# Prologue rework: on-chip broadcast of the input norm gain, warm-up matmul placement, gate-weight loading and scratch reuse

A Trainium2 kernel in Tile, reviewed for correctness before it was run.

## The reference

~~~python
import jax, jax.numpy as jnp
from jax import lax
import numpy as np
D_MODEL = 1024
BATCH = 1
SEQ = 512
DEPTH = 1
FOX_HEADS = 8
FOX_HEAD_DIM = 64
FOX_WIDTH = FOX_HEADS * FOX_HEAD_DIM
FOX_Q_BLOCK = 128
MOBA_HEADS = 8
MOBA_HEAD_DIM = 64
MOBA_WIDTH = MOBA_HEADS * MOBA_HEAD_DIM
MOBA_BLOCK = 256
MOBA_TOPK = 3
MOBA_Q_CHUNK = 16
MLSTM_HEADS = 4
MLSTM_QK_DIM = 64
MLSTM_V_DIM = 128
MLSTM_QK_WIDTH = MLSTM_HEADS * MLSTM_QK_DIM
MLSTM_V_WIDTH = MLSTM_HEADS * MLSTM_V_DIM
MLSTM_CHUNK = 64
MLSTM_CONV = 4
N_BRANCHES = 3
BRANCH_WIDTH = 512
RMS_EPS = 1e-6
NEG = -1e30
SPLIT_SIZES = (
    FOX_WIDTH, FOX_WIDTH, FOX_WIDTH, FOX_WIDTH, FOX_HEADS,
    MOBA_WIDTH, MOBA_WIDTH, MOBA_WIDTH, MOBA_WIDTH,
    2 * MLSTM_QK_WIDTH, MLSTM_V_WIDTH, MLSTM_V_WIDTH, MLSTM_V_WIDTH,
    MLSTM_HEADS, MLSTM_HEADS,
    N_BRANCHES * D_MODEL,
)
IN_WIDTH = int(sum(SPLIT_SIZES))
SPLIT_POINTS = tuple(int(v) for v in np.cumsum(SPLIT_SIZES)[:-1])
kernel_name = "hybrid_fox_moba_mlstm_gated_parallel"
def rms_norm(x, g):
    xf = x.astype(jnp.float32)
    y = xf * lax.rsqrt(jnp.mean(xf * xf, axis=-1, keepdims=True) + RMS_EPS)
    return (y * g.astype(jnp.float32)).astype(x.dtype)
def head_rms_norm(y, g, n_heads):
    b, s, w = y.shape
    yf = y.astype(jnp.float32).reshape(b, s, n_heads, w // n_heads)
    yf = yf * lax.rsqrt(jnp.mean(yf * yf, axis=-1, keepdims=True) + RMS_EPS)
    return (yf.reshape(b, s, w) * g.astype(jnp.float32)).astype(y.dtype)
def to_heads(t, n_heads):
    b, s, w = t.shape
    return t.reshape(b, s, n_heads, w // n_heads).transpose(0, 2, 1, 3)
def from_heads(t):
    b, h, s, d = t.shape
    return t.transpose(0, 2, 1, 3).reshape(b, s, h * d)
def alibi_slopes(n_heads):
    return 2.0 ** (-8.0 * (jnp.arange(n_heads, dtype=jnp.float32) + 1.0) / n_heads)
def causal_depthwise_conv(x, w):
    kw = w.shape[0]
    s = x.shape[1]
    xp = jnp.pad(x, ((0, 0), (kw - 1, 0), (0, 0)))
    return sum(xp[:, j:j + s] * w[j] for j in range(kw))
def forgetting_attention(q, k, v, log_f):
    b, h, s, d = q.shape
    nqb = s // FOX_Q_BLOCK
    scale = d ** -0.5
    c = jnp.cumsum(log_f, axis=-1)
    k_pos = jnp.arange(s)
    qb = q.reshape(b, h, nqb, FOX_Q_BLOCK, d).transpose(2, 0, 1, 3, 4)
    cb = c.reshape(b, h, nqb, FOX_Q_BLOCK).transpose(2, 0, 1, 3)
    q_pos = k_pos.reshape(nqb, FOX_Q_BLOCK)
    def one_block(args):
        q_blk, c_blk, pos = args
        logits = jnp.einsum('bhqd,bhkd->bhqk', q_blk, k).astype(jnp.float32) * scale
        logits = logits + c_blk[..., :, None] - c[..., None, :]
        logits = jnp.where(pos[:, None] >= k_pos[None, :], logits, NEG)
        p = jax.nn.softmax(logits, axis=-1)
        return jnp.einsum('bhqk,bhkd->bhqd', p.astype(v.dtype), v)
    out = lax.map(one_block, (qb, cb, q_pos))
    return out.transpose(1, 2, 0, 3, 4).reshape(b, h, s, d)
def moba_attention(q, k, v, slopes):
    b, h, s, d = q.shape
    scale = d ** -0.5
    nb = -(-s // MOBA_BLOCK)
    pad = nb * MOBA_BLOCK - s
    k_p = jnp.pad(k, ((0, 0), (0, 0), (0, pad), (0, 0)))
    v_p = jnp.pad(v, ((0, 0), (0, 0), (0, pad), (0, 0)))
    k_blocks = k_p.reshape(b, h, nb, MOBA_BLOCK, d)
    v_blocks = v_p.reshape(b, h, nb, MOBA_BLOCK, d)
    k_mean = jnp.mean(k_blocks.astype(jnp.float32), axis=3).astype(k.dtype)
    topk = min(MOBA_TOPK, nb)
    n_chunks = s // MOBA_Q_CHUNK
    qc = q.reshape(b, h, n_chunks, MOBA_Q_CHUNK, d).transpose(2, 0, 1, 3, 4)
    blk_ids = jnp.arange(nb)
    offs = jnp.arange(MOBA_BLOCK)
    bi = jnp.arange(b)[:, None, None, None]
    hi = jnp.arange(h)[None, :, None, None]
    m = slopes.astype(jnp.float32)
    def one_chunk(args):
        q_c, c_idx = args
        start = c_idx * MOBA_Q_CHUNK
        q_pos = start + jnp.arange(MOBA_Q_CHUNK)
        own = start // MOBA_BLOCK
        gate = jnp.einsum('bhqd,bhnd->bhqn', q_c, k_mean).astype(jnp.float32)
        gate = jnp.where(blk_ids < own, gate, NEG)
        _, sel = lax.top_k(gate, topk)
        sel_valid = jnp.arange(topk) < own
        k_sel = k_blocks[bi, hi, sel]
        v_sel = v_blocks[bi, hi, sel]
        sel_pos = sel[..., None] * MOBA_BLOCK + offs
        s_sel = jnp.einsum('bhqd,bhqnkd->bhqnk', q_c, k_sel).astype(jnp.float32) * scale
        dist_sel = (q_pos[:, None, None] - sel_pos).astype(jnp.float32)
        s_sel = s_sel - m[None, :, None, None, None] * dist_sel
        s_sel = jnp.where(sel_valid[:, None], s_sel, NEG)
        k_own = lax.dynamic_slice_in_dim(k_p, own * MOBA_BLOCK, MOBA_BLOCK, axis=2)
        v_own = lax.dynamic_slice_in_dim(v_p, own * MOBA_BLOCK, MOBA_BLOCK, axis=2)
        own_pos = own * MOBA_BLOCK + offs
        s_own = jnp.einsum('bhqd,bhkd->bhqk', q_c, k_own).astype(jnp.float32) * scale
        dist_own = (q_pos[:, None] - own_pos[None, :]).astype(jnp.float32)
        s_own = s_own - m[None, :, None, None] * dist_own
        s_own = jnp.where(dist_own >= 0, s_own, NEG)
        nsel = topk * MOBA_BLOCK
        logits = jnp.concatenate(
            [s_sel.reshape(b, h, MOBA_Q_CHUNK, nsel), s_own], axis=-1)
        p = jax.nn.softmax(logits, axis=-1).astype(v.dtype)
        p_sel = p[..., :nsel].reshape(b, h, MOBA_Q_CHUNK, topk, MOBA_BLOCK)
        p_own = p[..., nsel:]
        return (jnp.einsum('bhqnk,bhqnkd->bhqd', p_sel, v_sel)
                + jnp.einsum('bhqk,bhkd->bhqd', p_own, v_own))
    out = lax.map(one_chunk, (qc, jnp.arange(n_chunks)))
    return out.transpose(1, 2, 0, 3, 4).reshape(b, h, s, d)
def mlstm_chunkwise(q, k, v, log_i, log_f):
    b, h, s, dqk = q.shape
    dv = v.shape[-1]
    L = MLSTM_CHUNK
    nc = s // L
    k = k * (dqk ** -0.5)
    def chunks(t):
        return jnp.moveaxis(t.reshape(b, h, nc, L, *t.shape[3:]), 2, 0)
    xs = tuple(chunks(t) for t in (q, k, v, log_i, log_f))
    tri = jnp.tril(jnp.ones((L, L), dtype=bool))
    def step(carry, inp):
        C, n, m = carry
        q_t, k_t, v_t, li, lf = inp
        qf = q_t.astype(jnp.float32)
        kf = k_t.astype(jnp.float32)
        vf = v_t.astype(jnp.float32)
        bcum = jnp.cumsum(lf, axis=-1)
        d_intra = jnp.where(tri, bcum[..., :, None] - bcum[..., None, :] + li[..., None, :], NEG)
        d_inter = bcum + m[..., None]
        m_t = jnp.maximum(d_inter, jnp.max(d_intra, axis=-1))
        w_intra = jnp.exp(d_intra - m_t[..., None])
        w_inter = jnp.exp(d_inter - m_t)
        qk = jnp.einsum('bhtd,bhsd->bhts', qf, kf) * w_intra
        num = (jnp.einsum('bhts,bhsv->bhtv', qk, vf)
               + w_inter[..., None] * jnp.einsum('bhvd,bhtd->bhtv', C, qf))
        den = jnp.sum(qk, axis=-1) + w_inter * jnp.einsum('bhd,bhtd->bht', n, qf)
        h_t = num / jnp.maximum(jnp.abs(den), jnp.exp(-m_t))[..., None]
        b_last = bcum[..., -1]
        d_state = b_last[..., None] - bcum + li
        m_new = jnp.maximum(b_last + m, jnp.max(d_state, axis=-1))
        w_prev = jnp.exp(b_last + m - m_new)
        w_s = jnp.exp(d_state - m_new[..., None])
        C_new = w_prev[..., None, None] * C + jnp.einsum('bhs,bhsv,bhsd->bhvd', w_s, vf, kf)
        n_new = w_prev[..., None] * n + jnp.einsum('bhs,bhsd->bhd', w_s, kf)
        return (C_new, n_new, m_new), h_t
    init = (jnp.zeros((b, h, dv, dqk), jnp.float32),
            jnp.zeros((b, h, dqk), jnp.float32),
            jnp.zeros((b, h), jnp.float32))
    _, hs = lax.scan(step, init, xs)
    return jnp.moveaxis(hs, 0, 2).reshape(b, h, s, dv).astype(v.dtype)
def hybrid_layer(x, norm_g, w_in, fox_b_f, mlstm_conv_w, mlstm_b_i, mlstm_b_f,
                 mlstm_head_g, w_branch, w_out, slopes):
    b, s, _ = x.shape
    hn = rms_norm(x, norm_g)
    proj = jnp.einsum('bsd,dc->bsc', hn, w_in)
    (a_q, a_k, a_v, a_z, a_f, b_q, b_k, b_v, b_z,
     c_qk, c_v, c_o, c_z, c_i, c_f, gates) = jnp.split(proj, SPLIT_POINTS, axis=-1)
    log_f_a = jax.nn.log_sigmoid((a_f + fox_b_f).astype(jnp.float32)).transpose(0, 2, 1)
    y_a = forgetting_attention(to_heads(a_q, FOX_HEADS), to_heads(a_k, FOX_HEADS),
                               to_heads(a_v, FOX_HEADS), log_f_a)
    y_a = from_heads(y_a) * jax.nn.silu(a_z)
    y_b = moba_attention(to_heads(b_q, MOBA_HEADS), to_heads(b_k, MOBA_HEADS),
                         to_heads(b_v, MOBA_HEADS), slopes)
    y_b = from_heads(y_b) * jax.nn.silu(b_z)
    qk = jax.nn.silu(causal_depthwise_conv(c_qk, mlstm_conv_w))
    c_q, c_k = jnp.split(qk, 2, axis=-1)
    log_i = (c_i + mlstm_b_i).astype(jnp.float32).transpose(0, 2, 1)
    log_f_c = jax.nn.log_sigmoid((c_f + mlstm_b_f).astype(jnp.float32)).transpose(0, 2, 1)
    h_c = mlstm_chunkwise(to_heads(c_q, MLSTM_HEADS), to_heads(c_k, MLSTM_HEADS),
                          to_heads(c_v, MLSTM_HEADS), log_i, log_f_c)
    h_c = from_heads(h_c) * jax.nn.sigmoid(c_o)
    y_c = head_rms_norm(h_c, mlstm_head_g, MLSTM_HEADS) * jax.nn.silu(c_z)
    ys = jnp.stack([y_a, y_b, y_c], axis=2)
    branch_out = jnp.einsum('bsnw,nwd->bsnd', ys, w_branch)
    g = jax.nn.sigmoid(gates).reshape(b, s, N_BRANCHES, D_MODEL)
    merged = jnp.sum(g * branch_out, axis=2)
    return x + jnp.einsum('bsd,de->bse', merged, w_out)
def setup_inputs(seed: int = 0) -> dict:
    key = jax.random.key(seed)
    ks = jax.random.split(key, 12)
    f32 = jnp.float32
    x = jax.random.normal(ks[0], (BATCH, SEQ, D_MODEL), f32)
    norm_g = 1.0 + 0.02 * jax.random.normal(ks[1], (DEPTH, D_MODEL), f32)
    w_in = jax.random.normal(ks[2], (DEPTH, D_MODEL, IN_WIDTH), f32) * D_MODEL ** -0.5
    fox_b_f = (jnp.linspace(1.0, 4.0, FOX_HEADS, dtype=f32)[None, :]
               + 0.05 * jax.random.normal(ks[3], (DEPTH, FOX_HEADS), f32))
    mlstm_conv_w = jax.random.normal(ks[4], (DEPTH, MLSTM_CONV, 2 * MLSTM_QK_WIDTH), f32) * MLSTM_CONV ** -0.5
    mlstm_b_i = 0.1 * jax.random.normal(ks[5], (DEPTH, MLSTM_HEADS), f32)
    mlstm_b_f = (jnp.linspace(3.0, 6.0, MLSTM_HEADS, dtype=f32)[None, :]
                 + 0.05 * jax.random.normal(ks[6], (DEPTH, MLSTM_HEADS), f32))
    mlstm_head_g = 1.0 + 0.02 * jax.random.normal(ks[7], (DEPTH, MLSTM_V_WIDTH), f32)
    w_branch = jax.random.normal(ks[8], (DEPTH, N_BRANCHES, BRANCH_WIDTH, D_MODEL), f32) * BRANCH_WIDTH ** -0.5
    w_out = jax.random.normal(ks[9], (DEPTH, D_MODEL, D_MODEL), f32) * (0.5 * D_MODEL ** -0.5)
    final_norm_g = 1.0 + 0.02 * jax.random.normal(ks[10], (D_MODEL,), f32)
    return {"x": x, "norm_g": norm_g, "w_in": w_in, "fox_b_f": fox_b_f,
            "mlstm_conv_w": mlstm_conv_w, "mlstm_b_i": mlstm_b_i, "mlstm_b_f": mlstm_b_f,
            "mlstm_head_g": mlstm_head_g, "w_branch": w_branch, "w_out": w_out,
            "final_norm_g": final_norm_g}
def reference(x, norm_g, w_in, fox_b_f, mlstm_conv_w, mlstm_b_i, mlstm_b_f,
              mlstm_head_g, w_branch, w_out, final_norm_g):
    slopes = alibi_slopes(MOBA_HEADS)
    for layer in range(DEPTH):
        x = hybrid_layer(x, norm_g[layer], w_in[layer], fox_b_f[layer], mlstm_conv_w[layer],
                         mlstm_b_i[layer], mlstm_b_f[layer], mlstm_head_g[layer],
                         w_branch[layer], w_out[layer], slopes)
    return rms_norm(x, final_norm_g)
_drawn_inputs = setup_inputs
def setup_inputs(seed=0):
    import zlib
    import numpy as np
    out = dict(_drawn_inputs(seed))
    spreads = {}
    factors = {'norm_g': 7.118, 'mlstm_b_i': 8.0, 'mlstm_head_g': 8.0, 'final_norm_g': 2.92}
    for name, (base, spread) in spreads.items():
        noise = np.random.default_rng([zlib.crc32(name.encode()), seed]).standard_normal(out[name].shape)
        drawn = base * np.exp(spread * noise) if base else spread * noise
        out[name] = __import__('jax').numpy.asarray(drawn.astype(out[name].dtype))
    for name, factor in factors.items():
        out[name] = (out[name] * factor).astype(out[name].dtype)
    return out
~~~

## The kernel before

This version passed the check below.

~~~python
from contextlib import ExitStack
import concourse.bass as bass
import concourse.tile as tile
from concourse import mybir
from concourse.masks import make_identity
from concourse._compat import with_exitstack
F32 = mybir.dt.float32
F32R = mybir.dt.float32r
AF = mybir.ActivationFunctionType
ALU = mybir.AluOpType
PSUM = bass.MemoryType.PSUM
DRAM = bass.MemoryType.DRAM
P = 128
S = 512
D = 1024
NB = S // P
KD = D // P
HD = 64
BW = 512
KB = BW // P
UC = 256
EPS = 1e-6
NEG = -1e30
BIG = 3e38
W_RAW = 2
W_SPLIT = 3
AHEAD = 3
FETCH = 5
UNIT = 6 * KD * S
A_Q, A_K, A_V, A_Z, A_F = 0, 512, 1024, 1536, 2048
B_Q, B_K, B_V, B_Z = 2056, 2568, 3080, 3592
C_QK, C_V, C_O, C_Z, C_I, C_F = 4104, 4616, 5128, 5640, 6152, 6156
GATES = 6160
R_CF, R_CI, R_AF = 0, 32, 64
LO = 8
NR = R_AF + 8
@with_exitstack
def hybrid_kernel(ctx: ExitStack, tc: tile.TileContext, x, norm_g, w_in, fox_b_f, mlstm_conv_w,
                  mlstm_b_i, mlstm_b_f, mlstm_head_g, w_branch, w_out, final_norm_g, out):
    nc = tc.nc
    x, out = x[0], out[0]
    w_in_v = w_in[0].rearrange("(k p) c -> p k c", p=P)
    w_out_v = w_out[0].rearrange("(k p) c -> p k c", p=P)
    w_br_v = [w_branch[0, n].rearrange("(k p) c -> p k c", p=P) for n in range(3)]
    const = ctx.enter_context(tc.tile_pool(name="const", bufs=1))
    hn_pool = ctx.enter_context(tc.tile_pool(name="hn", bufs=1))
    wpool = ctx.enter_context(tc.tile_pool(name="w", bufs=1))
    ypool = ctx.enter_context(tc.tile_pool(name="y", bufs=1))
    ev = ctx.enter_context(tc.tile_pool(name="ev", bufs=4))
    small = ctx.enter_context(tc.tile_pool(name="small", bufs=8))
    dram = ctx.enter_context(tc.tile_pool(name="scratch", bufs=1, space=DRAM))
    ps_pj = ctx.enter_context(tc.tile_pool(name="ps_pj", bufs=3, space=PSUM))
    ps_s = ctx.enter_context(tc.tile_pool(name="ps_s", bufs=2, space=PSUM))
    ps_t = ctx.enter_context(tc.tile_pool(name="ps_t", bufs=2, space=PSUM))
    ps_o = ctx.enter_context(tc.tile_pool(name="ps_o", bufs=1, space=PSUM))
    def split(hi, lo, src, scale=1.0):
        nc.scalar.activation(hi, src, AF.Copy, scale=scale)
        if scale == 1.0:
            nc.vector.tensor_tensor(lo, src, hi.bitcast(F32), ALU.subtract)
        else:
            nc.vector.scalar_tensor_tensor(lo, src, scale, hi.bitcast(F32), op0=ALU.mult, op1=ALU.subtract)
    class Unit:
        def __init__(self, view, c0, nk=KD, pool=None):
            self.view, self.c0, self.nk, self.pool = view, c0, nk, pool
            self.halves = [None] * (nk // 4)
            self.raws = [None] * (nk // 4)
        def fetch(self, h):
            raw = wpool.tile([P, 4, UC], F32, name="w_raw", bufs=W_RAW)
            nc.sync.dma_start(raw, self.view[:, 4 * h:4 * h + 4, self.c0:self.c0 + UC])
            self.raws[h] = raw
        def load(self, h, eng=None):
            if self.halves[h] is not None:
                return
            if self.raws[h] is None:
                self.fetch(h)
            pool, bufs = (self.pool or split_pool)[0]
            raw = self.raws[h]
            hi = pool.tile([P, 4, UC], F32R, name="w_hi", bufs=bufs)
            lo = pool.tile([P, 4, UC], F32R, name="w_lo", bufs=bufs)
            nc.scalar.activation(hi, raw, AF.Copy)
            (eng or nc.vector).tensor_tensor(lo, raw, hi.bitcast(F32), ALU.subtract)
            self.halves[h] = hi, lo
    class Quarter(Unit):
        def __init__(self, c, q, pool=None):
            super().__init__(w_out_v, c * BW, 4, pool)
            self.q = q
        def fetch(self, h):
            raw = wpool.tile([P, 4, UC], F32, name="w_raw", bufs=W_RAW)
            nc.sync.dma_start(raw.rearrange("p (k a) c -> p k (a c)", k=2),
                              self.view[:, 2 * self.q:2 * self.q + 2, self.c0:self.c0 + BW])
            self.raws[h] = raw
        def wide(self):
            return [t.rearrange("p (k a) c -> p k (a c)", k=2) for t in self.halves[0]]
    split_pool = [(wpool, W_SPLIT)]
    fin_pool = []
    queue = []
    look = [1, 1]
    def ahead(u, h):
        i = queue.index((u, h))
        for w, hw in queue[i:i + look[0]]:
            w.load(hw)
        for w, hw in queue[i + look[0]:i + look[1]]:
            if w.raws[hw] is None:
                w.fetch(hw)
    def proj_cols(u, act_hi, act_lo, evac):
        banks = [ps_pj.tile([P, S], F32, name="pj") for _ in range(2)]
        for h in range(u.nk // 4):
            ahead(u, h)
            hi, lo = u.halves[h]
            for b in range(2):
                cs = slice(b * P, b * P + P)
                bank = banks[b]
                for kk in range(4):
                    k = 4 * h + kk
                    nc.tensor.matmul(bank, hi[:, kk, cs], act_hi(k), start=k == 0, stop=False)
                    nc.tensor.matmul(bank, hi[:, kk, cs], act_lo(k), start=False, stop=False)
                    nc.tensor.matmul(bank, lo[:, kk, cs], act_hi(k), start=False, stop=k == u.nk - 1)
                    if k == u.nk - 1:
                        evac(b, bank)
                    yield 3 * S
    def proj_rows(u, act_hi, act_lo, evac, per=2):
        for tp in range(NB // per):
            bank = ps_pj.tile([P, per, UC], F32, name="pj")
            for t in range(per):
                tb = per * tp + t
                reg = bank[:, t]
                ts_ = slice(tb * P, tb * P + P)
                for h in range(2):
                    ahead(u, h)
                    hi, lo = u.halves[h]
                    for kk in range(4):
                        k = 4 * h + kk
                        nc.tensor.matmul(reg, act_hi(k)[:, ts_], hi[:, kk], start=k == 0, stop=False)
                        nc.tensor.matmul(reg, act_hi(k)[:, ts_], lo[:, kk], start=False, stop=False)
                        nc.tensor.matmul(reg, act_lo(k)[:, ts_], hi[:, kk], start=False, stop=k == KD - 1)
                        if k == KD - 1 and t == per - 1:
                            evac(tp, bank)
                        yield 3 * UC
    def run(*mains):
        for m in mains:
            for _ in m:
                pass
    def weave(mains, total, side, part=1.0):
        done, at = 0, 0
        for m in mains:
            for cost in m:
                at += cost
                while done < len(side) and at * len(side) >= part * total * (done + 1):
                    side[done]()
                    done += 1
        for f in side[done:]:
            f()
    ident = const.tile([P, P], F32, name="ident")
    make_identity(nc, ident)
    mask_q = const.tile([P, P], F32, name="mask_q")
    nc.gpsimd.memset(mask_q, 0.0)
    nc.gpsimd.affine_select(out=mask_q, in_=mask_q, pattern=[[-1, P]], compare_op=ALU.is_ge,
                            fill=NEG, base=0, channel_multiplier=1)
    mask_s = const.tile([P, P], F32, name="mask_s")
    nc.gpsimd.memset(mask_s, 0.0)
    nc.gpsimd.affine_select(out=mask_s, in_=mask_s, pattern=[[1, P]], compare_op=ALU.is_ge,
                            fill=NEG, base=0, channel_multiplier=-1)
    alibi = const.tile([P, S], F32, name="alibi")
    nc.gpsimd.iota(alibi, pattern=[[1, S]], base=P - S, channel_multiplier=-1,
                   allow_small_or_imprecise_dtypes=True)
    nc.gpsimd.affine_select(out=alibi, in_=alibi, pattern=[[-1, S]], compare_op=ALU.is_ge,
                            fill=NEG, base=S - P, channel_multiplier=1)
    eps_t = const.tile([P, 1], F32, name="eps_t")
    nc.gpsimd.memset(eps_t, EPS)
    mhalf = const.tile([P, 1], F32, name="mhalf")
    nc.gpsimd.memset(mhalf, -0.5)
    ones_r = const.tile([P, P], F32R, name="ones_r")
    nc.vector.tensor_scalar(ones_r, ident, 0.0, 1.0, op0=ALU.mult, op1=ALU.add)
    h_hi = hn_pool.tile([P, KD, S], F32R, name="h_hi")
    h_lo = hn_pool.tile([P, KD, S], F32R, name="h_lo")
    hh = lambda k: h_hi[:, k]
    hl = lambda k: h_lo[:, k]
    a_col = const.tile([P, NB, 4], F32, name="a_col")
    NGV = KB + 4 * KB
    gv = const.tile([P, NGV], F32, name="gv")
    gv4 = const.tile([P, KB], F32, name="gv4")
    scr = dram.tile([16, S], F32, name="scr")
    scr_r = dram.tile([4, S], F32, name="scr_r")
    merged = hn_pool.tile([P, KD, S], F32, name="merged")
    phase = ExitStack()
    att = phase.enter_context(tc.tile_pool(name="att", bufs=1))
    def new_bias():
        return att.tile([P, S], F32, name="bias", bufs=4)
    b_f = const.tile([NR, 1], F32, name="b_f")
    nc.vector.memset(b_f, 0.0)
    w_f = const.tile([P, KD, 16], F32, name="w_f")
    ctx.enter_context(tc.manual_schedule(engines={mybir.EngineType.PE}))
    def gate_rows():
        w_fs = att.tile([P, KD, P], F32R, name="pth", bufs=2)
        nc.vector.tensor_scalar(w_fs, h_hi[:, :, S - P:S].bitcast(F32), 0.0, None, op0=ALU.mult)
        for c, r, n in ((0, R_CF, 4), (4, R_CI, 4), (8, R_AF, 8)):
            split(w_fs[:, :, r:r + n], w_fs[:, :, r + LO:r + LO + n], w_f[:, :, c:c + n])
        fps = ps_pj.tile([P, S], F32, name="pj")
        for k in range(KD):
            nc.tensor.matmul(fps, w_fs[:, k], hh(k), start=k == 0, stop=False)
            nc.tensor.matmul(fps, w_fs[:, k], hl(k), start=False, stop=k == KD - 1)
        pre, shifted, lg, ones_s = (new_bias() for _ in range(4))
        cum = ev.tile([P, S], F32, name="ev")
        nc.scalar.activation(pre, fps, AF.Copy)
        nc.sync.dma_start(shifted[0:NR], pre[LO:LO + NR])
        nc.vector.scalar_tensor_tensor(pre[0:NR], pre[0:NR], b_f, shifted[0:NR], op0=ALU.add, op1=ALU.add)
        nc.scalar.activation(lg[0:NR], pre[0:NR], AF.Abs)
        nc.scalar.activation(lg[0:NR], lg[0:NR], AF.Exp, scale=-1.0)
        nc.scalar.activation(lg[0:NR], lg[0:NR], AF.Ln, bias=1.0)
        nc.vector.scalar_tensor_tensor(lg[0:NR], pre[0:NR], 0.0, lg[0:NR], op0=ALU.min, op1=ALU.subtract)
        nc.gpsimd.memset(ones_s, 1.0)
        nc.vector.tensor_tensor_scan(cum[0:NR], ones_s[0:NR], lg[0:NR], 0.0, op0=ALU.mult, op1=ALU.add)
        af = slice(R_AF, R_AF + 8)
        nc.scalar.activation(lg[af], cum[af], AF.Copy, scale=-1.0)
        nc.sync.dma_start(scr[0:8], lg[af])
        a_row, nm, em = shifted[0:4], ones_s[0:4], lg[0:4]
        nc.scalar.activation(a_row, pre[R_CI:R_CI + 4], AF.Copy)
        nc.vector.tensor_tensor(a_row, a_row, cum[0:4], ALU.subtract)
        nc.vector.tensor_tensor_scan(nm, a_row, a_row, 0.0, op0=ALU.max, op1=ALU.max)
        nc.vector.tensor_scalar(nm, nm, -1.0, None, op0=ALU.mult)
        nc.sync.dma_start(scr[8:12], nm)
        nc.vector.tensor_tensor(em, nm, cum[0:4], ALU.subtract)
        nc.scalar.activation(em, em, AF.Exp)
        nc.sync.dma_start(scr[12:16], em)
        def columns():
            aps = ps_o.tile([P, S], F32, name="po")
            for b in range(NB):
                nc.tensor.transpose(aps[:, 4 * b:4 * b + 4], a_row[:, b * P:(b + 1) * P], ident[0:4, 0:4])
            nc.vector.tensor_copy(a_col, aps[:, 0:4 * NB].rearrange("p (b h) -> p b h", h=4))
        return columns
    def rows(e):
        return slice(HD * e, HD * e + HD), slice(HD - HD * e, P - HD * e)
    def make_q(src, scale, name):
        res = []
        for e in range(2):
            r, o = rows(e)
            t = stk.tile([P, S], F32R, name=name)
            nc.scalar.activation(t[r], src[r], AF.Copy, scale=scale)
            nc.vector.scalar_tensor_tensor(t[o], src[r], scale, t[r].bitcast(F32),
                                           op0=ALU.mult, op1=ALU.subtract)
            res.append(t)
        return res
    def make_k(src, scale, name):
        res = []
        for e in range(2):
            r, o = rows(e)
            th = stk.tile([P, S], F32R, name=name + "h")
            tl = stk.tile([P, S], F32R, name=name + "l")
            nc.scalar.activation(th[r], src[r], AF.Copy, scale=scale)
            nc.vector.scalar_tensor_tensor(tl[r], src[r], scale, th[r].bitcast(F32),
                                           op0=ALU.mult, op1=ALU.subtract)
            nc.sync.dma_start(th[o].bitcast(F32), th[r].bitcast(F32))
            nc.sync.dma_start(tl[o].bitcast(F32), tl[r].bitcast(F32))
            res.append((th, tl))
        return res
    def silu2(bank, tag="zs"):
        z = att.tile([P, S], F32, name=tag, bufs=4)
        t = ev.tile([P, S], F32, name="ev")
        nc.scalar.activation(t, bank, AF.Tanh, scale=0.5)
        nc.vector.scalar_tensor_tensor(z, t, 1.0, bank, op0=ALU.add, op1=ALU.mult)
        return z
    def new_y():
        return (ypool.tile([P, S], F32R, name="y_hi", bufs=6),
                ypool.tile([P, S], F32R, name="y_lo", bufs=6))
    class Group:
        def __init__(self, g, cq, ck, cv, cz, bias, ys):
            self.g, self.bias, self.ys = g, bias, ys
            self.q, self.k, self.z = [], [], []
            self.u = {n: Unit(w_in_v, c + g * UC) for n, c in (("q", cq), ("k", ck), ("v", cv), ("z", cz))}
        def units(self, order):
            return [self.u[n] for n in order]
        def mains(self, order):
            return [getattr(self, "proj_" + n)() for n in order]
        def proj_q(self):
            def evac(b, bank):
                self.q += make_q(bank, HD ** -0.5, "sq_")
            yield from proj_cols(self.u["q"], hh, hl, evac)
        def proj_k(self):
            def evac(b, bank):
                self.k += make_k(bank, 1.0, "sk_")
            yield from proj_cols(self.u["k"], hh, hl, evac)
        def proj_z(self):
            yield from proj_cols(self.u["z"], hh, hl, lambda b, bank: self.z.append(silu2(bank)))
        def proj_v(self):
            self.v = att.tile([P, NB, 2, 2 * P], F32R, name="v", bufs=2)
            def evac(tp, bank):
                src = bank.rearrange("p t (r a b) -> p (t r) a b", r=2, b=HD)
                v = self.v[:, 2 * tp:2 * tp + 2].rearrange("p t r c -> p (t r) c")
                hi = v.rearrange("p r (a b) -> p r a b", b=HD)[:, :, 0:4:3, :]
                lo = v[:, :, HD:3 * HD].rearrange("p r (a b) -> p r a b", b=HD)
                nc.scalar.activation(hi, src, AF.Copy)
                nc.vector.tensor_tensor(lo, src, hi.bitcast(F32), ALU.subtract)
            yield from proj_rows(self.u["v"], hh, hl, evac)
        def scores(self, n):
            h, half = divmod(n, 2)
            if half == 0:
                self.bt = self.bias(4 * self.g + h)
            whole, diag = self.bt
            kh, kl = self.k[h]
            self.pr[n] = []
            for i in (2 * half, 2 * half + 1):
                w = (i + 1) * P
                sp = ps_s.tile([P, S], F32, name="sp")
                qs = self.q[h][:, i * P:(i + 1) * P]
                nc.tensor.matmul(sp[:, :w], qs, kh[:, :w], start=True, stop=False)
                nc.tensor.matmul(sp[:, :w], qs, kl[:, :w], start=False, stop=True)
                pr = (att.tile([P, S], F32, name="pr", bufs=2) if half else
                      att.tile([P, 2 * P], F32, name="pr0", bufs=2))
                nmax = small.tile([P, 1], F32, name="nmax")
                if diag is None:
                    nc.vector.tensor_tensor_reduce(pr[:, :w], sp[:, :w], whole[:, S - w:S], -1.0, BIG,
                                                   ALU.add, ALU.min, nmax)
                else:
                    dmax = small.tile([P, 1], F32, name="dmax") if i else nmax
                    ds_ = slice(w - P, w)
                    nc.vector.tensor_tensor_reduce(pr[:, ds_], sp[:, ds_], diag[:, ds_], -1.0, BIG,
                                                   ALU.add, ALU.min, dmax)
                    if i:
                        nc.vector.tensor_tensor_reduce(pr[:, :w - P], sp[:, :w - P], whole[:, :w - P], -1.0,
                                                       dmax, ALU.add, ALU.min, nmax)
                den = small.tile([P, 1], F32, name="den")
                nc.scalar.activation(pr[:, :w], pr[:, :w], AF.Exp, bias=nmax, scale=-1.0, accum_out=den)
                rden = small.tile([P, 1], F32, name="rden")
                nc.vector.reciprocal(rden, den)
                nc.scalar.activation(pr[:, :w], pr[:, :w], AF.Copy, scale=rden)
                self.pr[n].append(pr)
        def transposes(self, n):
            half = n % 2
            pth = att.tile([P, NB, 2 * P], F32R, name="pth", bufs=2)
            ptl = att.tile([P, NB, 2 * P], F32R, name="ptl", bufs=2)
            for ii, pr in enumerate(self.pr.pop(n)):
                i = 2 * half + ii
                tp = ps_t.tile([P, S], F32, name="pt")
                for j in range(i + 1):
                    nc.tensor.transpose(tp[:, j * P:(j + 1) * P], pr[:, j * P:(j + 1) * P], ident)
                cs = slice(ii * P, ii * P + P)
                split(pth[:, 0:i + 1, cs], ptl[:, 0:i + 1, cs],
                      tp[:, :(i + 1) * P].rearrange("p (j q) -> p j q", q=P))
            self.pt[n] = pth, ptl
        def values(self, n):
            h, half = divmod(n, 2)
            p, e = divmod(h, 2)
            pth, ptl = self.pt.pop(n)
            if half == 0:
                self.po = ps_o.tile([P, S], F32, name="po")
            po = self.po
            last = 2 * half + 1
            for j in range(last + 1):
                o0 = P if j == last else 0
                reg = po[:, half * 2 * P + o0:(half + 1) * 2 * P]
                vj = self.v[:, j, p, e * P:e * P + P]
                nc.tensor.matmul(reg, vj, pth[:, j, o0:], start=j == 0, stop=False)
                nc.tensor.matmul(reg, vj, ptl[:, j, o0:], start=False, stop=j == last)
            if half == 1:
                r, o = rows(e)
                if e == 0:
                    self.comb = ev.tile([P, S], F32, name="ev")
                comb = self.comb
                nc.scalar.activation(comb[r], po[o], AF.Copy)
                nc.vector.tensor_tensor(comb[r], po[r], comb[r], ALU.add)
                if e == 1:
                    nc.vector.scalar_tensor_tensor(comb, comb, 0.5, self.z[p], op0=ALU.mult, op1=ALU.mult)
                    y = new_y()
                    split(y[0], y[1], comb)
                    self.ys.append(y)
        def side(self):
            self.pr, self.pt = {}, {}
            steps = []
            for n in range(10):
                if n < 8:
                    steps.append(lambda n=n: self.scores(n))
                if 0 < n < 9:
                    steps.append(lambda n=n: self.transposes(n - 1))
                if n > 1:
                    steps.append(lambda n=n: self.values(n - 2))
            return steps
    def row_bcast(row):
        t = new_bias()
        nc.sync.dma_start(t, scr[row:row + 1, :].partition_broadcast(P))
        return t
    def add_mask(t, mask):
        d = new_bias()
        nc.gpsimd.tensor_tensor(d.rearrange("p (a b) -> p a b", b=P), t.rearrange("p (a b) -> p a b", b=P),
                                mask[:, None, :].to_broadcast([P, NB, P]), ALU.add)
        return d
    def fox_bias(h):
        whole = row_bcast(h)
        return whole, add_mask(whole, mask_q)
    def moba_bias(h):
        t = new_bias()
        nc.gpsimd.tensor_scalar(t, alibi, 2.0 ** -(h + 1), None, op0=ALU.mult)
        return t, None
    class Merge:
        def __init__(self, n, ys, emit):
            self.ys, self.emit = ys, emit
            self.g = [Unit(w_in_v, GATES + n * D + u * UC) for u in range(D // UC)]
            self.b = [Unit(w_br_v[n], u * UC, KB) for u in range(D // UC)]
        def units(self):
            return [u for pair in zip(self.g, self.b) for u in pair]
        def main(self):
            for u in range(D // UC):
                ts_ = []
                def gate(b, bank):
                    t = ev.tile([P, S], F32, name="ev")
                    nc.scalar.activation(t, bank, AF.Tanh, scale=0.5)
                    ts_.append(t)
                yield from proj_cols(self.g[u], hh, hl, gate)
                yield from proj_cols(self.b[u], lambda k: self.ys[k][0], lambda k: self.ys[k][1],
                                     lambda b, bank: self.emit(2 * u + b, ts_[b], bank))
    def emit_first(d, t, b):
        nc.vector.scalar_tensor_tensor(merged[:, d], t, 1.0, b, op0=ALU.add, op1=ALU.mult)
    def emit_add(d, t, b):
        nc.vector.scalar_tensor_tensor(t, t, 1.0, b, op0=ALU.add, op1=ALU.mult)
        nc.vector.tensor_tensor(merged[:, d], merged[:, d], t, ALU.add)
    class Mlstm:
        def __init__(self, ys):
            self.ys = ys
            self.q, self.k, self.v, self.o, self.z = [], [], [], [], []
            self.u = {n + str(i): Unit(w_in_v, c + i * UC) for i in range(2)
                      for n, c in (("x", C_QK), ("v", C_V), ("o", C_O), ("z", C_Z))}
        def units(self, order):
            return [self.u[n] for n in order]
        def mains(self, order):
            return [getattr(self, "proj_" + n[0])(int(n[1])) for n in order]
        def proj_x(self, i):
            def evac(b, bank):
                blk = 2 * i + b
                wv = lambda j: gv[:, KB + j * KB + blk:KB + j * KB + blk + 1]
                acc = ev.tile([P, S], F32, name="ev")
                nc.scalar.activation(acc, bank, AF.Copy, scale=wv(3))
                for j in (2, 1, 0):
                    sh = 3 - j
                    nc.vector.scalar_tensor_tensor(acc[:, sh:], bank[:, :S - sh], wv(j), acc[:, sh:],
                                                   op0=ALU.mult, op1=ALU.add)
                t = ev.tile([P, S], F32, name="ev")
                nc.scalar.activation(t, acc, AF.Tanh, scale=0.5)
                nc.vector.scalar_tensor_tensor(acc, t, 1.0, acc, op0=ALU.add, op1=ALU.mult)
                if i == 0:
                    self.q += make_k(acc, 0.5, "sk_")
                else:
                    self.k += make_q(acc, 0.5 * HD ** -0.5, "sq_")
            yield from proj_cols(self.u[f"x{i}"], hh, hl, evac)
        def proj_v(self, i):
            v = att.tile([P, NB, 2, 2 * P], F32R, name="v", bufs=2)
            self.v.append(v)
            def evac(tp, bank):
                vt = v[:, 2 * tp:2 * tp + 2].rearrange("p t r c -> p (t r) c")
                split(vt[:, :, 0:P], vt[:, :, P:2 * P], bank.rearrange("p t (r c) -> p (t r) c", r=2))
            yield from proj_rows(self.u[f"v{i}"], hh, hl, evac)
        def proj_o(self, i):
            def evac(b, bank):
                t = att.tile([P, S], F32, name="so", bufs=4)
                nc.scalar.activation(t, bank, AF.Tanh, scale=0.5)
                self.o.append(t)
            yield from proj_cols(self.u[f"o{i}"], hh, hl, evac)
        def proj_z(self, i):
            yield from proj_cols(self.u[f"z{i}"], hh, hl, lambda b, bank: self.z.append(silu2(bank)))
        def weights(self, m):
            h, j = divmod(m, NB)
            if j == 0:
                self.nmb = row_bcast(8 + h)
                self.nmd = add_mask(self.nmb, mask_s)
            nmb, nmd = self.nmb, self.nmd
            qh, ql = self.q[h]
            t0 = j * P
            n = S - t0
            ks = self.k[h][:, t0:t0 + P]
            sp = ps_s.tile([P, S], F32, name="sp")
            nc.tensor.matmul(sp[:, :n], ks, qh[:, t0:], start=True, stop=False)
            nc.tensor.matmul(sp[:, :n], ks, ql[:, t0:], start=False, stop=True)
            w = att.tile([P, S], F32, name="pr", bufs=2)
            bias = a_col[:, j, h:h + 1]
            nc.scalar.activation(w[:, 0:P], nmd[:, t0:t0 + P], AF.Exp, bias=bias)
            if n > P:
                nc.scalar.activation(w[:, P:n], nmb[:, t0 + P:], AF.Exp, bias=bias)
            nc.vector.tensor_tensor(w[:, :n], sp[:, :n], w[:, :n], ALU.mult)
            wh = att.tile([P, S], F32R, name="pth", bufs=2)
            wl = att.tile([P, S], F32R, name="ptl", bufs=2)
            split(wh[:, :n], wl[:, :n], w[:, :n])
            self.w[m] = wh, wl
            if j == 0:
                self.sum = ev.tile([P, S], F32, name="ev")
                nc.gpsimd.tensor_copy(self.sum, w)
            else:
                nc.vector.tensor_tensor(self.sum[:, t0:], self.sum[:, t0:], w[:, :n], ALU.add)
            if j == NB - 1:
                self.sums[h] = (att.tile([P, S], F32R, name="sum_h"), att.tile([P, S], F32R, name="sum_l"))
                split(self.sums[h][0], self.sums[h][1], self.sum)
        def values(self, m):
            h, j = divmod(m, NB)
            t0 = j * P
            n = S - t0
            wh, wl = self.w.pop(m)
            if j == 0:
                self.num = ps_o.tile([P, S], F32, name="po")
            num = self.num
            v = self.v[h // 2]
            vh, vl = v[:, j, h % 2, 0:P], v[:, j, h % 2, P:2 * P]
            nc.tensor.matmul(num[:, t0:], vh, wh[:, :n], start=j == 0, stop=False)
            nc.tensor.matmul(num[:, t0:], vh, wl[:, :n], start=False, stop=False)
            nc.tensor.matmul(num[:, t0:], vl, wh[:, :n], start=False, stop=j == NB - 1)
            if j == NB - 1:
                den = ps_t.tile([P, S], F32, name="pt")
                sh, sl = self.sums.pop(h)
                nc.tensor.matmul(den, ones_r, sh, start=True, stop=False)
                nc.tensor.matmul(den, ones_r, sl, start=False, stop=True)
                nc.scalar.activation(self.dall[32 * h:32 * h + 32], den[32 * h:32 * h + 32], AF.Abs)
                u = self.o[h]
                nc.vector.scalar_tensor_tensor(u, u, 1.0, num, op0=ALU.add, op1=ALU.mult)
                sq = ev.tile([P, S], F32, name="ev")
                nc.scalar.activation(sq, u, AF.Square, scale=0.5)
                self.sq = (att.tile([P, S], F32R, name="pth", bufs=2),
                           att.tile([P, S], F32R, name="ptl", bufs=2))
                split(self.sq[0], self.sq[1], sq)
        def squares(self, h):
            ms = ps_t.tile([P, S], F32, name="pt")
            nc.tensor.matmul(ms, ones_r, self.sq[0], start=True, stop=False)
            nc.tensor.matmul(ms, ones_r, self.sq[1], start=False, stop=True)
            hr = slice(32 * h, 32 * h + 32)
            nc.scalar.activation(self.msall[hr], ms[hr], AF.Copy, scale=1.0 / P)
        def finish(self):
            dall = self.dall
            em_all = new_bias()
            for h in range(4):
                nc.sync.dma_start(em_all[32 * h:32 * h + 32], scr[12 + h:13 + h].partition_broadcast(32))
            nc.vector.tensor_tensor(dall, dall, em_all, ALU.max)
            nc.vector.scalar_tensor_tensor(dall, dall, EPS, dall, op0=ALU.mult, op1=ALU.mult)
            nc.vector.tensor_tensor(dall, dall, self.msall, ALU.add)
            nc.scalar.activation(dall, dall, AF.Sqrt)
            nc.vector.reciprocal(dall, dall)
            for h in range(4):
                nc.sync.dma_start(scr_r[h:h + 1], dall[32 * h:32 * h + 1])
            for h in range(4):
                u = self.o[h]
                r = new_bias()
                nc.sync.dma_start(r, scr_r[h:h + 1].partition_broadcast(P))
                nc.vector.scalar_tensor_tensor(u, u, gv4[:, h:h + 1], self.z[h], op0=ALU.mult, op1=ALU.mult)
                nc.vector.tensor_tensor(u, u, r, ALU.mult)
                y = new_y()
                split(y[0], y[1], u)
                self.ys.append(y)
        def side(self):
            self.w, self.sums = {}, {}
            def start():
                self.dall, self.msall = new_bias(), new_bias()
                self.weights(0)
            steps = [start]
            for m in range(4 * NB):
                h, j = divmod(m, NB)
                if m + 1 < 4 * NB:
                    steps.append(lambda m=m: self.weights(m + 1))
                steps.append(lambda m=m: self.values(m))
                if j == 1 and h:
                    steps.append(lambda h=h: self.squares(h - 1))
            steps += [lambda: None] * 2
            steps.append(lambda: self.squares(3))
            steps.append(self.finish)
            return steps
    ys_a, ys_b, ys_c = [], [], []
    fox = [Group(g, A_Q, A_K, A_V, A_Z, fox_bias, ys_a) for g in range(2)]
    moba = [Group(g, B_Q, B_K, B_V, B_Z, moba_bias, ys_b) for g in range(2)]
    mlstm = Mlstm(ys_c)
    merge_a = Merge(0, ys_a, emit_first)
    merge_c = Merge(2, ys_c, emit_add)
    m_order = ("o0", "o1", "v0", "z0", "x0", "x1", "v1", "z1")
    out_q = [[Quarter(c, q, fin_pool if c == 0 or q == 3 else None) for q in range(4)] for c in range(2)]
    def emit_last(d, t, b):
        emit_add(d, t, b)
        split(m_hi[:, d], m_lo[:, d], merged[:, d], 0.5)
    merge_b = Merge(1, ys_b, emit_last)
    order = (fox[0].units("vqkz") + fox[1].units("vzqk") + mlstm.units(m_order) + merge_a.units()
              + moba[0].units("vqkz") + moba[1].units("vzqk") + merge_c.units())
    mb = merge_b.units()
    order += mb[:4] + out_q[0][:1] + mb[4:6] + out_q[0][1:2] + mb[6:7] + out_q[0][2:3] + mb[7:] + out_q[0][3:]
    order += out_q[1]
    queue += [(u, h) for u in order for h in range(u.nk // 4)]
    def prologue():
        with tc.tile_pool(name="init", bufs=1) as init:
            first, second = fox[0].u["v"], fox[0].u["q"]
            warm = init.tile([P, 1], F32, name="warm")
            idle = init.tile([P, S], F32R, name="idle")
            nc.vector.memset(idle.bitcast(F32), 0.0)
            spin = ps_pj.tile([P, S], F32, name="pj")
            def keep_busy(n):
                for _ in range(n):
                    nc.tensor.matmul(spin, idle[:, 0:P], idle, start=True, stop=True)
            keep_busy(18)
            g_in = init.tile([P, D], F32, name="g_in")
            xs = [init.tile([P, D], F32, name=f"x{t}") for t in range(NB)]
            for t in range(NB):
                nc.sync.dma_start(xs[t], x[t * P:(t + 1) * P])
                if t == 0:
                    nc.sync.dma_start(g_in, norm_g[0].partition_broadcast(P))
                if t < 2:
                    first.fetch(t)
            for h in range(2):
                second.fetch(h)
            gr = init.tile([NGV, P], F32, name="gr")
            nc.sync.dma_start(w_f[:, :, 0:4], w_in_v[:, :, C_F:C_F + 4])
            nc.sync.dma_start(w_f[:, :, 4:8], w_in_v[:, :, C_I:C_I + 4])
            nc.sync.dma_start(w_f[:, :, 8:16], w_in_v[:, :, A_F:A_F + 8])
            nc.sync.dma_start(b_f[R_CF:R_CF + 4], mlstm_b_f.rearrange("o h -> h o"))
            nc.sync.dma_start(b_f[R_CI:R_CI + 4], mlstm_b_i.rearrange("o h -> h o"))
            nc.sync.dma_start(b_f[R_AF:R_AF + 8], fox_b_f.rearrange("o h -> h o"))
            nc.sync.dma_start(gr[0:KB], mlstm_head_g[0].rearrange("(k p) -> k p", p=P))
            nc.sync.dma_start(gr[KB:NGV], mlstm_conv_w[0].rearrange("j (k p) -> (j k) p", p=P))
            ss = init.tile([P, NB], F32, name="ss")
            rstd = init.tile([P, NB], F32, name="rstd")
            def square(t):
                sq = merged[:, 2 * t:2 * t + 2].rearrange("p a b -> p (a b)")
                nc.scalar.activation(sq, xs[t], AF.Square, accum_out=ss[:, t:t + 1])
            def normalise(t):
                st, rt = ss[:, t:t + 1], rstd[:, t:t + 1]
                nc.vector.tensor_scalar(st, st, 1.0 / D, EPS, op0=ALU.mult, op1=ALU.add)
                nc.gpsimd.tensor_tensor(rt, st, mhalf, ALU.pow)
                for c in range(2):
                    hs = slice(c * BW, (c + 1) * BW)
                    nc.vector.scalar_tensor_tensor(xs[t][:, hs], xs[t][:, hs], rt, g_in[:, hs],
                                                   op0=ALU.mult, op1=ALU.mult)
            def transpose(t):
                cs = slice(t * P, (t + 1) * P)
                for kp, (pool, name) in enumerate(((ps_t, "pt"), (ps_s, "sp"))):
                    tp = pool.tile([P, S], F32, name=name)
                    for kk in range(4):
                        k = 4 * kp + kk
                        nc.tensor.transpose(tp[:, kk * P:(kk + 1) * P], xs[t][:, k * P:(k + 1) * P], ident)
                    ks_ = slice(4 * kp, 4 * kp + 4)
                    split(h_hi[:, ks_, cs], h_lo[:, ks_, cs], tp.rearrange("p (k q) -> p k q", q=P))
            proj = fox[0].proj_v()
            def halves_of(n):
                for _ in range(n * KD // 2):
                    next(proj)
            with tc.manual_schedule(engines={mybir.EngineType.Activation, mybir.EngineType.DVE,
                                             mybir.EngineType.Pool}):
                nc.scalar.activation(warm, eps_t, AF.Square)
                square(0)
                normalise(0)
                first.load(0)
                transpose(0)
                keep_busy(2)
                square(1)
                normalise(1)
                halves_of(1)
                first.load(1)
                transpose(1)
                square(2)
                halves_of(1)
                normalise(2)
                square(3)
                halves_of(1)
                normalise(3)
                transpose(2)
                halves_of(1)
                transpose(3)
                second.load(0)
                halves_of(2)
                second.load(1)
                look[:] = AHEAD, FETCH
            gps = ps_o.tile([P, S], F32, name="po")
            nc.tensor.transpose(gps[:, 0:NGV], gr, ident[0:NGV, 0:NGV])
            nc.vector.tensor_copy(gv, gps[:, 0:NGV])
            nc.vector.tensor_scalar(gv4, gv[:, 0:KB], 0.25, None, op0=ALU.mult)
            run(proj)
    prologue()
    stk = phase.enter_context(tc.tile_pool(name="stk", bufs=4))
    a_columns = gate_rows()
    run(*fox[0].mains("qkz"))
    a_columns()
    weave(fox[1].mains("vzqk"), 4 * UNIT, fox[0].side(), 0.85)
    weave(mlstm.mains(m_order), 8 * UNIT, fox[1].side(), 0.6)
    weave([merge_a.main()] + moba[0].mains("vqkz"), 10 * UNIT, mlstm.side(), 0.75)
    weave(moba[1].mains("vzqk"), 4 * UNIT, moba[0].side(), 0.85)
    weave([merge_c.main()], 6 * UNIT, moba[1].side())
    phase.close()
    fin = ctx.enter_context(tc.tile_pool(name="fin", bufs=1))
    fin_pool.append((fin, 4))
    m_hi = fin.tile([P, KD, S], F32R, name="m_hi")
    m_lo = fin.tile([P, KD, S], F32R, name="m_lo")
    xr = fin.tile([P, NB, D], F32, name="xr")
    nc.sync.dma_start(xr, x.rearrange("(t p) d -> p t d", p=P))
    g_bc = fin.tile([P, D], F32, name="g_bc")
    nc.sync.dma_start(g_bc, final_norm_g.partition_broadcast(P))
    run(merge_b.main())
    fss = fin.tile([P, NB, 2], F32, name="fss")
    frs = fin.tile([P, NB], F32, name="frs")
    def out_block(c, tb):
        ts_ = slice(tb * P, tb * P + P)
        bank = ps_pj.tile([P, BW], F32, name="pj")
        for q, w in enumerate(out_q[c]):
            if tb == 0:
                ahead(w, 0)
            hi, lo = w.wide()
            for kk in range(2):
                k = 2 * q + kk
                nc.tensor.matmul(bank, m_hi[:, k, ts_], hi[:, kk], start=k == 0, stop=False)
                nc.tensor.matmul(bank, m_hi[:, k, ts_], lo[:, kk], start=False, stop=False)
                nc.tensor.matmul(bank, m_lo[:, k, ts_], hi[:, kk], start=False, stop=k == KD - 1)
        xt = xr[:, tb, c * BW:(c + 1) * BW]
        nc.vector.tensor_tensor(xt, bank, xt, ALU.add)
        sq = ev.tile([P, S], F32, name="ev")
        nc.scalar.activation(sq, xt, AF.Square, scale=D ** -0.5, accum_out=fss[:, tb, c:c + 1])
        yt = ev.tile([P, S], F32, name="ev") if c else xt
        nc.vector.tensor_tensor(yt, xt, g_bc[:, c * BW:(c + 1) * BW], ALU.mult)
        y_out[c, tb] = yt
    y_out = {}
    def out_rows(tb):
        s1 = frs[:, tb:tb + 1]
        nc.vector.scalar_tensor_tensor(s1, fss[:, tb, 0:1], fss[:, tb, 1:2], eps_t, op0=ALU.add, op1=ALU.add)
        nc.gpsimd.tensor_tensor(s1, s1, mhalf, ALU.pow)
        rows_ = slice(tb * P, tb * P + P)
        for c, eng in ((0, nc.sync), (1, nc.scalar)):
            yt = y_out[c, tb]
            if c:
                nc.scalar.activation(yt, yt, AF.Copy, scale=s1)
            else:
                nc.vector.tensor_scalar(yt, yt, s1, None, op0=ALU.mult)
            eng.dma_start(out[rows_, c * BW:(c + 1) * BW], yt)
    for c in range(2):
        for tb in range(NB):
            out_block(c, tb)
            if c == 0 and tb == 1:
                out_q[1][2].load(0)
            if c:
                out_rows(tb)
_INS = ['x', 'norm_g', 'w_in', 'fox_b_f', 'mlstm_conv_w', 'mlstm_b_i', 'mlstm_b_f', 'mlstm_head_g',
        'w_branch', 'w_out', 'final_norm_g']
_OUTS = [((1, 512, 1024), 'float32')]
def kernel(**inputs):
    import numpy as _np
    import concourse.bacc as _bacc
    import concourse.tile as _tile
    from concourse import mybir as _mybir
    from concourse.bass_utils import run_bass_kernel_spmd as _run
    nc = _bacc.Bacc("TRN2", target_bir_lowering=False, num_devices=1)
    arrays, args = {}, []
    for name in _INS:
        a = _np.ascontiguousarray(inputs[name])
        arrays[f"in_{name}_dram"] = a
        args.append(nc.dram_tensor(f"in_{name}_dram", a.shape, _mybir.dt.from_np(a.dtype), kind="ExternalInput").ap())
    for i, (shape, dtype) in enumerate(_OUTS):
        dt = _mybir.dt.from_np(_np.dtype(dtype))
        args.append(nc.dram_tensor(f"out_{i}_dram", shape, dt, kind="ExternalOutput").ap())
    with _tile.TileContext(nc) as tc:
        hybrid_kernel(tc, *args)
    r = _run(nc, [arrays], core_ids=[0])
    return r.results[0]["out_0_dram"]
~~~

## The change

The prologue stops loading `norm_g` through a 128-way partition-broadcast DMA. It loads an 8×128 tile and spreads it over all partitions with selector matmuls into two PSUM banks, which `normalise` then reads directly. These matmuls also replace part of the PE warm-up, so the `spin` tile moves to the `sp` pool to leave `pj` for the gain. The mLSTM input and forget gate columns, adjacent in `w_in`, now arrive in one DMA, and the small gain/convolution staging tile borrows an unused corner of `merged`.

~~~diff
--- before.py
+++ after.py
@@ -192,9 +192,9 @@
     ctx.enter_context(tc.manual_schedule(engines={mybir.EngineType.PE}))
     def gate_rows():
         w_fs = att.tile([P, KD, P], F32R, name="pth", bufs=2)
         nc.vector.tensor_scalar(w_fs, h_hi[:, :, S - P:S].bitcast(F32), 0.0, None, op0=ALU.mult)
-        for c, r, n in ((0, R_CF, 4), (4, R_CI, 4), (8, R_AF, 8)):
+        for c, r, n in ((4, R_CF, 4), (0, R_CI, 4), (8, R_AF, 8)):
             split(w_fs[:, :, r:r + n], w_fs[:, :, r + LO:r + LO + n], w_f[:, :, c:c + n])
         fps = ps_pj.tile([P, S], F32, name="pj")
         for k in range(KD):
             nc.tensor.matmul(fps, w_fs[:, k], hh(k), start=k == 0, stop=False)
@@ -579,26 +579,38 @@
             first, second = fox[0].u["v"], fox[0].u["q"]
             warm = init.tile([P, 1], F32, name="warm")
             idle = init.tile([P, S], F32R, name="idle")
             nc.vector.memset(idle.bitcast(F32), 0.0)
-            spin = ps_pj.tile([P, S], F32, name="pj")
+            spin = ps_s.tile([P, S], F32, name="sp")
             def keep_busy(n):
                 for _ in range(n):
                     nc.tensor.matmul(spin, idle[:, 0:P], idle, start=True, stop=True)
-            keep_busy(18)
-            g_in = init.tile([P, D], F32, name="g_in")
             xs = [init.tile([P, D], F32, name=f"x{t}") for t in range(NB)]
+            g8, sel = init.tile([KD, P], F32, name="g8"), init.tile([KD, KD, P], F32R, name="sel")
+            g8h, g8l = (init.tile([KD, P], F32R, name=f"g8{c}") for c in "hl")
+            nc.scalar.dma_start(g8, norm_g[0].rearrange("(k p) -> k p", p=P))
             for t in range(NB):
                 nc.sync.dma_start(xs[t], x[t * P:(t + 1) * P])
-                if t == 0:
-                    nc.sync.dma_start(g_in, norm_g[0].partition_broadcast(P))
                 if t < 2:
                     first.fetch(t)
+            g_in = [ps_o.tile([P, BW], F32, name="po"), ps_pj.tile([P, BW], F32, name="pj")]
+            nc.vector.tensor_copy(sel, ident[0:KD, 0:KD, None].to_broadcast([KD, KD, P]))
+            split(g8h, g8l, g8)
+            def spread(c):
+                for kk in range(4):
+                    k = 4 * c + kk
+                    reg = g_in[c][:, kk * P:(kk + 1) * P]
+                    nc.tensor.matmul(reg, sel[:, k], g8h, start=True, stop=False)
+                    nc.tensor.matmul(reg, sel[:, k], g8l, start=False, stop=True)
+            keep_busy(5)
+            spread(0)
+            keep_busy(2)
+            spread(1)
+            keep_busy(1)
             for h in range(2):
                 second.fetch(h)
-            gr = init.tile([NGV, P], F32, name="gr")
-            nc.sync.dma_start(w_f[:, :, 0:4], w_in_v[:, :, C_F:C_F + 4])
-            nc.sync.dma_start(w_f[:, :, 4:8], w_in_v[:, :, C_I:C_I + 4])
+            gr = merged[0:NGV, KD - 1, 0:P]
+            nc.sync.dma_start(w_f[:, :, 0:8], w_in_v[:, :, C_I:C_I + 8])
             nc.sync.dma_start(w_f[:, :, 8:16], w_in_v[:, :, A_F:A_F + 8])
             nc.sync.dma_start(b_f[R_CF:R_CF + 4], mlstm_b_f.rearrange("o h -> h o"))
             nc.sync.dma_start(b_f[R_CI:R_CI + 4], mlstm_b_i.rearrange("o h -> h o"))
             nc.sync.dma_start(b_f[R_AF:R_AF + 8], fox_b_f.rearrange("o h -> h o"))
@@ -606,17 +618,17 @@
             nc.sync.dma_start(gr[KB:NGV], mlstm_conv_w[0].rearrange("j (k p) -> (j k) p", p=P))
             ss = init.tile([P, NB], F32, name="ss")
             rstd = init.tile([P, NB], F32, name="rstd")
             def square(t):
-                sq = merged[:, 2 * t:2 * t + 2].rearrange("p a b -> p (a b)")
+                sq = merged[:, 0:2].rearrange("p a b -> p (a b)")
                 nc.scalar.activation(sq, xs[t], AF.Square, accum_out=ss[:, t:t + 1])
             def normalise(t):
                 st, rt = ss[:, t:t + 1], rstd[:, t:t + 1]
                 nc.vector.tensor_scalar(st, st, 1.0 / D, EPS, op0=ALU.mult, op1=ALU.add)
                 nc.gpsimd.tensor_tensor(rt, st, mhalf, ALU.pow)
                 for c in range(2):
                     hs = slice(c * BW, (c + 1) * BW)
-                    nc.vector.scalar_tensor_tensor(xs[t][:, hs], xs[t][:, hs], rt, g_in[:, hs],
+                    nc.vector.scalar_tensor_tensor(xs[t][:, hs], xs[t][:, hs], rt, g_in[c],
                                                    op0=ALU.mult, op1=ALU.mult)
             def transpose(t):
                 cs = slice(t * P, (t + 1) * P)
                 for kp, (pool, name) in enumerate(((ps_t, "pt"), (ps_s, "sp"))):
~~~

## The check

The check is the build for the chip, then a run in the instruction-level simulator with its race detector on. The run must end, and the outputs must be finite and agree with the reference within bounds. The ways it can end:

A. it passes
B. a data race: two accesses to the same memory (SBUF, PSUM or DRAM) that nothing orders, a PSUM bank conflict among them
C. a semaphore race: a wait that different increments can meet, or an increment or clear that is not ordered with a wait and can change what the wait sees
D. deadlock or hang: instructions wait on each other for ever, whether the build finds the cycle, the simulator stops, or the run times out
E. NaN or inf turns up in an output or on the way
F. wrong values: finite, but they differ from the reference by more than the check allows
G. a read of memory that was never written or still holds another tile's data, or an access out of bounds
H. the build refuses the kernel: no space, an operand or instruction that the hardware rules do not allow, or a check of the builder such as low-precision accumulation
I. the chip stops the program with an error

## The review, before the run

**PSUM slots.** The pools hold 3 `pj`, 2 `sp`, 2 `pt` and 1 `po`, eight banks in all.
- `g_in[0]` holds the only `po` slot until the last read in `normalise(3)`. The next `po` tile is `gps`, written on PE after the manual block. Nothing earlier on PE needs `po`, so there is no cycle.
- `g_in[1]` holds one `pj` slot over the same span. `proj_rows` opens one bank at its 1st yield and another at its 17th, which is 1 + 2 = 3. The four `halves_of(1)` calls make 16 yields, so the second bank opens only in `halves_of(2)`, after `normalise(3)`.
- `spin` takes one `sp` slot and `transpose(0)` the other. `transpose(1)` needs a third, but the last `keep_busy(2)` comes before it on PE, and `spin` has no reader.

**Engine order.** PE runs `keep_busy(5)`, `spread(0)`, `keep_busy(2)`, `spread(1)`, `keep_busy(1)`, then `transpose(0)`. `spread` needs `sel` and `g8h`/`g8l`, whose producers are traced before the inner manual block. Those depend only on `ident` and the `g8` DMA, not on any manual instruction. `normalise(0)` waits for both spreads, and neither spread waits for it.

**Accumulation bits.** Each 128-column group in `spread` is closed by `start=False, stop=True` before the next `start=True` clears the bank's bits. The Trainium skill's PSUM page says the clear touches bits and not data, so finished columns survive. `proj_rows` already puts two sequential groups in one bank. The four groups cover all 512 columns.

**Broadcast values.** `sel[p,k,m]` is `ident[p,k]`, so the product is `g8[k,n]` on every output partition. Column `kk*P+n` of `g_in[c]` is gain element `(4c+kk)*128+n`, which matches `hs`. The selector is exactly 1.0 or 0, and the hi/lo split keeps the error close to fp32. Both operands are F32R and N=128 already occurs in `scores`. K=8 is new for F32R, but nothing shown forbids it.

**DVE operands.** `normalise` reads `xs` and `rt` from SBUF and only `g_in[c]` from PSUM, so it has one PSUM tensor input. PE does not write those banks while they are read.

**Borrowed scratch.** `gr` is `merged[0:20, 7, 0:128]`. The old `square(3)` wrote `merged[:, 6:8]` and would have overlapped it. Now every `square` writes `merged[:, 0:2]`, which is disjoint. The repeated writes are on ACT in manual order and are never read. The PE transpose of `gr` precedes `emit_first` by a tracked dependency.

A possible cycle is `square(0)` waiting for the `gr` DMA behind `second.fetch`, which waits for `first.load(0)`. It would need dependencies coarser than the written regions. SP is also not manually ordered, so the ready `gr` DMA can go ahead of a fetch that has no slot.

**Gate columns.** `C_I=6152` and `C_F=6156` are adjacent, so `w_f[:, :, 0:8]` holds I in 0:4 and F in 4:8. The tuples `(4, R_CF, 4)` and `(0, R_CI, 4)` follow that order. The `b_f` rows are unchanged.

**SBUF space.** This budget is tight. The persistent pools plus `att` come to about 188,200 bytes per partition, and `stk` adds 24,576, against about 212,800 usable. The new `init` holds `idle` 2048, four `xs` 16,384, `sel` 4096, three 512-byte gain tiles and three small ones, about 24,160 bytes. That is more than before, but still below `stk`, which later takes the same space and already fitted.

**Other reads.** All of `g8`, `sel` and `gr` is written before it is read. The slices `[8, 8, None]` and `to_broadcast` follow the form already used by `add_mask`.

The least trusted place is the `spread`/`g_in` block: F32R with K=8, and two long-held PSUM banks among manually ordered engines. The counts above close the slot question.

Chances: A 0.91, B 0.01, C 0.005, D 0.025, E 0.005, F 0.015, G 0.01, H 0.015, I 0.005.

Forecast: A

## The result

The version passed the check.

## An earlier try

An earlier version of this change read memory that it had not written, or went out of bounds:

~~~text
RuntimeError: Attempt to read data for sbuf tensor sel_141 (id: 28) accessed memory that's uninitialized
~~~

From that version to this one:

~~~diff
--- before.py
+++ after.py
@@ -593,6 +593,8 @@
                 if t < 2:
                     first.fetch(t)
             g_in = [ps_o.tile([P, BW], F32, name="po"), ps_pj.tile([P, BW], F32, name="pj")]
+            nc.vector.tensor_copy(sel, ident[0:KD, 0:KD, None].to_broadcast([KD, KD, P]))
+            split(g8h, g8l, g8)
             def spread(c):
                 for kk in range(4):
                     k = 4 * c + kk
@@ -643,8 +645,6 @@
             with tc.manual_schedule(engines={mybir.EngineType.Activation, mybir.EngineType.DVE,
                                              mybir.EngineType.Pool}):
                 nc.scalar.activation(warm, eps_t, AF.Square)
-                nc.vector.tensor_copy(sel, ident[0:KD, 0:KD, None].to_broadcast([KD, KD, P]))
-                split(g8h, g8l, g8)
                 square(0)
                 normalise(0)
                 first.load(0)
~~~

## Which parts matter

Each of these was run through the same check:

- the change without its part at lines 196 to 196 (from `for c, r, n in ((0, R_CF, 4), (4, R_CI, 4), (8, R_AF, 8)):`) of the kernel before: gave wrong values ("output 0 (1, 512, 1024): relative error 8.456e-01 (under 2e-2 is asked for); farthest at (0, 495, 769): -10.801924705505371 for 2.4997873306274414")
- the change without its part at lines 583 to 583 (from `spin = ps_pj.tile([P, S], F32, name="pj")`) of the kernel before: passed the check
- the change without its part at lines 587 to 600 (from `keep_busy(18)`) of the kernel before: was refused by the build ("AssertionError: scalar_tensor_tensor partition size mismatch: AP[0] has 128 partitions, AP[2] has 1024 partitions /   line 744, in kernel: hybrid_kernel(tc, *args) /   line 664, in hybrid_kernel: prologue()")

## Why

**Order of `sel` and the gain split.** This is the place the earlier try decides. That version traced `nc.vector.tensor_copy(sel, ...)` and `split(g8h, g8l, g8)` inside the inner manual block, after the `warm` activation there and after the calls `spread(0)` and `spread(1)`. Tile derives a read-after-write edge from accesses already traced. A matmul reading `sel[:, k]` with no earlier writer gets no such edge. The simulator stopped with "accessed memory that's uninitialized" on `sel_141`. The passing version moves the same two lines above `def spread(c)`, so both producers are in the history when the matmuls are traced. The calls themselves did not move.

**Gate columns.** The single DMA from `C_I:C_I + 8` puts the input gate in `w_f` columns 0:4 and the forget gate in 4:8, because `C_I` is 6152 and `C_F` is 6156. The tuples `(4, R_CF, 4)` and `(0, R_CI, 4)` must follow. With the old tuples kept, the run gave a relative error of 8.456e-01 against a bound of 2e-2. Every access stayed ordered and in bounds; only the meaning of the rows was exchanged.

**Shape of `g_in`.** It is now a list of two tiles, and `normalise` reads `g_in[c]`. With lines 587 to 600 put back, `g_in` is one `[P, D]` tile, so `g_in[c]` takes one row and leaves a leading dimension of 1024. The build refused it: "AP[0] has 128 partitions, AP[2] has 1024 partitions". That run also put back the old `gr` and the old gate DMAs, so it says nothing about those separately.

**PSUM slots.** `g_in[1]` holds one of three `pj` slots until `normalise(3)`. `proj` opens its first bank in the first `halves_of(1)`. Its second bank opens at the 17th yield, in `halves_of(2)`, traced after `normalise(3)`. Leaving `spin` in `pj` also passed. Its last use is `keep_busy(2)`, which precedes the first `halves_of(1)` on PE, so its slot is free before the fourth `pj` tile, the second bank of `proj`, is wanted. Moving `spin` is therefore not needed for correctness.

`g_in[0]` holds the only `po` slot. The next `po` tile is `gps`, whose transpose is traced after the manual block. A `po` use on PE before `normalise(3)` would have waited on the slot's readers; not run.

**Accumulation in one bank.** `spread` runs four groups per bank, one after another. Each ends with `stop=True` before the next `start=True`. The clear affects status bits and leaves finished columns alone. By the PSUM page, opening all four groups first and adding the `g8l` products afterwards would on a chip overwrite three of the four partial sums; not run.

**Borrowed scratch.** `gr` is `merged[0:NGV, KD - 1, 0:P]`. The old `square(3)` wrote blocks 6 and 7. It would come after the `gr` DMAs and before the transpose of `gr`, so Tile would order all three and `gv` would be built from squares. The new `merged[:, 0:2]` avoids this. That combination was not run.

**Not settled.** The error of the passing version is not shown, so the margin of the split gain is unknown. No run isolates the merged gate DMA, `gr` or the new `square` target. SBUF space is confirmed only in that the build accepted it.

## On a chip

The simulator pass does not show how a chip rounds F32R products in the eight-row `spread` matmuls, and nothing shown settles that. That the four groups may share one bank rests on the Trainium skill's PSUM page, which measures on trn2 that the first matmul of a group clears status bits and not data.

## The review in hindsight

The forecast was right. The steps that carried it were the count of `pj` slots against the 17th yield, the match of `C_I` and `C_F` with the new tuples, and the comparison of `gr` with the old target of `square(3)`. The run with the old tuples confirms the second of these.

One closure was too thin. The review said that "All of `g8`, `sel` and `gr` is written before it is read" without a line, and elsewhere noted only that the producers "are traced before the inner manual block". That answers a deadlock question. The fact that mattered is that they are traced before the calls to `spread`; the earlier try failed on exactly this.

The argument for `spin` in the `sp` pool is correct, but the run with `spin` left in `pj` shows that the move was not required.

## What to carry to other kernels

When a producer moves relative to its consumer, compare where both are traced: a read traced before its writer gets no read-after-write dependency on it, and here it ended as an uninitialised read. When two loads are merged into one, re-derive the column order and follow it into every consumer's indices, because the slip here gave ordered, finite, wrong values. When one tile becomes a list of tiles, check each indexing site for its new meaning.
